# A change to a kernel

A Trainium2 kernel in raw Bass. Each change is traced through the code before it is run; then its result is given, and at the end why.

## The inputs

From the reference program:

~~~python
D_MODEL = 2048
BATCH = 1
SEQ = 256
DEPTH = 2
N_A_LAYERS = DEPTH // 2
N_B_LAYERS = DEPTH - N_A_LAYERS
SSM_WIDTH = D_MODEL // 2
SSM_GROUP = 16
SSM_GROUPS = SSM_WIDTH // SSM_GROUP
SSM_STATE = 64
DT_MIN = 0.001
DT_MAX = 0.1
N_HEADS = 16
HEAD_DIM = 128
N_KV_HEADS = 4
HEADS_PER_KV = N_HEADS // N_KV_HEADS
ATTN_WIDTH = N_HEADS * HEAD_DIM
KV_WIDTH = N_KV_HEADS * HEAD_DIM
N_BRANCH = 3
CMP_BLOCK = 32
CMP_STRIDE = 16
SEL_BLOCK = 64
N_SELECT = 16
WINDOW = 512
Q_BLOCK = 64
B_IN_WIDTH = ATTN_WIDTH * (1 + N_BRANCH) + N_BRANCH * N_HEADS
LN_EPS = 1e-5
DEEPNORM_ALPHA = (2 * DEPTH) ** 0.25
DEEPNORM_BETA = (8 * DEPTH) ** -0.25
MASK_VALUE = -1e30
FORCE_SCORE = 1e6
DEPTH_2 = 1
DIFF_WIDTH = D_MODEL // 2
SB_WIDTH = D_MODEL - DIFF_WIDTH
DIFF_QK_DIM = 64
DIFF_V_DIM = 2 * DIFF_QK_DIM
DIFF_HEADS = DIFF_WIDTH // DIFF_V_DIM
SB_HEAD_DIM = 128
SB_HEADS = SB_WIDTH // SB_HEAD_DIM
D_FF = 4 * D_MODEL
ROPE_THETA = 500000.0
ROPE_FRACTION_DEN = 4
BLOCK_Q = 128
def setup_inputs(seed=0):
    out = dict(first_inputs(seed))
    for name, value in second_inputs(seed + 1).items():
        if name != "x":
            out[name + "_2"] = value
    return out
def setup_inputs(seed=0):
    import zlib
    import numpy as np
    out = dict(_drawn_inputs(seed))
    spreads = {}
    factors = {'a_lam_re': 64.0,
     'a_b_re': 3.596,
     'a_b_im': 3.661,
     'a_c_re': 3.674,
     'a_c_im': 3.496,
     'a_b_glu': 38.178,
     'cmp_pos_k': 61.542,
     'cmp_pos_v': 8.0,
     'lambda_q1_2': 8.0,
     'lambda_k1_2': 8.0}
    for name, (base, spread) in spreads.items():
        noise = np.random.default_rng([zlib.crc32(name.encode()), seed]).standard_normal(out[name].shape)
        drawn = base * np.exp(spread * noise) if base else spread * noise
        out[name] = jnp.asarray(drawn.astype(out[name].dtype))
    for name, factor in factors.items():
        out[name] = (out[name] * factor).astype(out[name].dtype)
    return out
~~~

## The kernel

This version passes the check below. Parts that the changes do not touch are left out, as marked.

~~~python
import math
import numpy as np
import concourse.bass as bass
from concourse import mybir
F32 = mybir.dt.float32
F32R = mybir.dt.float32r
ALU = mybir.AluOpType
ACT = mybir.ActivationFunctionType
AX_X = mybir.AxisListType.X
P = 128
TOK = 256
NT = TOK // P
# ... lines 13 to 20 left out
NST = 32
PH, NB = 4, TOK // 4
QST = NST // 4
# ... lines 24 to 62 left out
    def wait(self, value=None):
# ... lines 64 to 67 left out
_CONST = {}
# ... lines 69 to 75 left out
def constants():
    c = np.zeros((P, CONST_W), np.float32)
    def put(name, value):
        at, width = _CONST[name]
        c[:, at:at + width] = value.reshape(P, width)
# ... lines 81 to 103 left out
def build(nc, ins, out):
# ... lines 105 to 108 left out
    def at(name, shape, dt, offset):
        return nc.alloc_sbuf_tensor_at(name, shape, dt, offset=offset)
# ... lines 111 to 113 left out
    RAW = at("raw", [P, SLOTS, 2, COLS], F32, base)
    WHL = at("w_high_low", [P, 2, SPLIT, 2, COLS], F32R, base + 32 * K1)
    WH, WL = (WHL[:, part, :, :, :] for part in range(2))
    XX = at("x_high_low", [P, KT, 2, TOK], F32R, base + 64 * K1)
    XH, XL = (XX[:, :, part, :] for part in range(2))
    X = at("x_rows", [P, NT, DM], F32, base + 96 * K1)
    HH = at("h_high", [P, KT, TOK], F32R, base + 112 * K1)
    HL = at("h_low", [P, KT, TOK], F32R, base + 128 * K1)
    placed = {}
    def region(start, limit):
        place = [start]
        def take(name, shape, dt=F32):
            size = int(np.prod(shape[1:])) * 4
            t = at(name, shape, dt, base + place[0])
            placed[name] = base + place[0]
# ... lines 129 to 132 left out
    END = 207 * K1 + 500
# ... lines 134 to 138 left out
    def const(name):
        a, w = _CONST[name]
        return CST[:, a:a + w]
    ID = const("ident")
    ID_R = small("ident_rounded", [P, P], F32R)
    STATS = at("ln_stats", [P, NT, 4, 6], F32, placed["param_rows"])
    CS = at("chunk_squares", [P, NT, 4], F32, placed["param_rows"] + 256)
    MV = small("mean_var", [P, NT, 2])
    LDT = at("log_dt_rows", [P, 2], F32, placed["mean_var"])
    RSTD = small("rstd", [P, 8])
    MHALF = small("minus_half", [P, 8])
    TINY = small("tiny", [P, 2])
    MS = small("mean_squares", [P, 8])
    HNC = small("head_gains", [P, 2])
    ssm = region(157 * K1, END)
    UT = ssm("u_cols", [P, CB, PH, NB])
    YT = ssm("y_cols", [P, CB, TOK])
    ZT = ssm("z_cols", [P, CB, TOK])
# ... lines 157 to 169 stand in the diff
    CXC = at("c_powers_compact", [P, 3, 2, QST, 16], F32, placed["z_cols"])
    BASE = at("rotation_base", [P, 2, NST, 16], F32, placed["transposed_tmp"])
    XF = [at("x_cols0", [P, KT // 2, TOK], F32, placed["u_cols"]), at("x_cols1", [P, KT // 2, TOK], F32, base + 112 * K1)]
    CX = [at(f"c_powers{i}", [P, PH, 2, QST, 2, 16], F32, base + (96 + 8 * i) * K1) for i in range(2)]
    GL = at("g_low", [P, CB, TOK], F32R, base + 96 * K1)
    core = region(112 * K1, 144 * K1)
    BT = core("b_rows", [P, QST, 2, P])
    BU = core("block_inputs", [P, 2, QST, NB])
    T1 = core("products_a", [P, 2, QST * NB])
    T2 = core("products_b", [P, 2, QST * NB])
    BB = core("b_powers", [P, 2, QST, PH, 2, 16])
    CC = core("c_compact", [P, 2, NST, 16])
    kv = region(157 * K1, END)
    KS = kv("k_slc_cols", [P, KVH, TOK])
    KW = kv("k_win_cols", [P, KVH, TOK])
    VS = kv("v_slc_rows", [P, NT, COLS])
    VW = kv("v_win_rows", [P, NT, COLS])
    KC = kv("k_cmp_cols", [P, 16, KVH])
# ... lines 188 to 191 left out
    KVC = at("kv_cmp", [P, 2, 2, CSTRIDE, TOK // CSTRIDE, 2, KVH], F32R, base + 112 * K1)
# ... lines 193 to 209 left out
    GT = at("gate_cols", [P, TOK], F32, placed["probs"])
    GW = at("gate_w", [P, KT, GATES], F32, base + kv_end)
    GWS = [at("gate_w_high", [P, KT, GATES], F32R, base + kv_end + 3 * K1),
           at("gate_w_low", [P, KT, GATES], F32R, base + kv_end + 6 * K1)]
    HN = at("normed_rows", [P, NT, DM], F32, base + 173 * K1)
    GB2 = at("gain_bias", [P, 2, DM], F32, base + 181 * K1)
    SQR = at("row_squares_out", [P, COLS], F32, base + 203 * K1)
# ... lines 217 to 226 left out
    SA, SB, SC = (at(f"stick_{x}", [P, 2, 384], F32, placed[y]) for x, y in zip("abc", ("probs_first", "probs_second", "mixed_cols")))
# ... lines 228 to 233 left out
    RD = at("root_diagonals", [P, NT, P], F32, placed["rotary_tmp"])
    LAM4 = at("lambda_rows", [P, 4, 64], F32, base + 206 * K1)
    LSM = at("lambda_small", [P, 8], F32, base + 207 * K1)
# ... lines 237 to 243 left out
    PAIRS = ACC + BANKS
# ... lines 245 to 247 left out
    slot_used = sem("slot_used")
    acc_free = sem("acc_free")
    act_part = sem("act_part")
# ... lines 251 to 267 left out
    zeroed = sem("zeroed")
    glu_bias = sem("glu_bias")
    ring_full, ring_read = sem("ring_full"), sem("ring_read")
    bb_ready, cx_first, cx_ready = sem("bb_ready"), sem("cx_first"), sem("cx_ready")
    bb_spread, cx_spread = sem("bb_spread"), sem("cx_spread")
    diag_ready, decay_ready = sem("diag_ready"), sem("decay_ready")
    inputs_read, scanned = sem("inputs_read"), sem("scanned")
# ... lines 275 to 315 left out
    def bu_fill(q, ri):
        return q_fill(q + 1) - 3 + ri
# ... lines 318 to 321 left out
    def _(sp):
# ... lines 323 to 341 left out
        for s in range(SLOTS):
            slot(U_AIN, s, rows_cols(A_IN, 2 * P * s, 0))
            if s in (1, 3, 4):
                x_piece(1 + (1, 3, 4).index(s))
# ... lines 346 to 411 left out
    def _(pe):
# ... lines 413 to 454 left out
        def tile_turn(first, n, rows=0):
            t, b = divmod(n, 4)
            if t:
                pe.wait_ge(tr_tmp, first + PORTIONS.index((0, 4 * b, 4)) + 1)
# ... lines 459 to 472 left out
        def transposes(first, rows, ready=None, i0=0, i1=8):
# ... lines 474 to 510 left out
        def c_turn(n):
# ... lines 512 to 516 left out
            for ri in range(2):
                for cb in range(4):
                    for w in range(2):
                        pick = ID.rearrange("p (s w c) -> p s w c", w=2, c=16)[:, :, w, :]
                        o = bank[64 * w:64 * w + 64, (4 * ri + cb) * 64:(4 * ri + cb + 1) * 64].rearrange("p (s c) -> p s c", c=16)
                        ins_ = nc.tensor.matmul(o, CN[:, ri, 4 * n + cb, :], pick, start=True, stop=True)
# ... lines 523 to 531 left out
        def u_turn():
            bank = ring(u_fill())
            pe.wait_ge(acc_free, 1)
            for st in range(QST):
                s4 = st % 4
                for k in range(PH):
                    ins_ = nc.tensor.matmul(bank[32 * k:32 * k + 32, st * NB:(st + 1) * NB], ID[:, 32 * s4:32 * s4 + 32],
                                            UT[:, st // 4, PH - 1 - k, :], start=True, stop=True)
            ins_.then_inc(ring_full, 1)
        def bu(q):
# ... lines 542 to 544 left out
            else:
                pe.wait_ge(ring_read, u_fill() + 1)
            for ri in range(2):
                bank = ring(bu_fill(q, ri))
                for st in range(QST):
                    ins_ = nc.tensor.matmul(bank[:, st * NB:(st + 1) * NB], BT[:, st, ri, :], UP[q % 2][:, st, :],
                                            start=True, stop=True)
                ins_.then_inc(ring_full, 1)
        def taps(q):
            pe.wait_ge(cx_first, q + 1)
            pe.wait_ge(cx_spread, q + 1)
            bank = ring(tap_fill(q))
            for cb in range(2):
                for s4 in range(4):
                    st = 4 * cb + s4
                    for ri in range(2):
                        cols = BB[:, ri, st, 0, :, :].rearrange("p w c -> p (w c)")
                        o = bank[32 * s4:32 * s4 + 32, 96 * cb:96 * cb + 96].rearrange("p (d c) -> p d c", d=3)
# ... lines 563 to 568 stand in the diff
            y_ = BK[3].rearrange("p (b t) -> p b t", b=2)
            for cb in range(2):
                nc.tensor.matmul(y_[:, cb, :], DG[:, cb, :], UT[:, 2 * q + cb, :, :].rearrange("p i n -> p (i n)"),
                                 start=cb == 0, stop=False, skip_group_check=True)
            pe.wait_ge(ring_read, tap_fill(q) + 1)
            for cb in range(2):
                for d in range(3):
                    ins_ = nc.tensor.matmul(y_[:, cb, d * NB:3 * NB], KD[:, cb, d, :],
                                            UT[:, 2 * q + cb, 0:3 - d, :].rearrange("p i n -> p (i n)"),
                                            start=False, stop=False, skip_group_check=True)
            ins_.then_inc(taps_done, 1)
        def y(q):
            pe.wait_ge(hs_ready, q + 1)
            y_ = BK[3].rearrange("p (b t) -> p b t", b=2)
            for cb in range(2):
                for i in range(PH):
                    for ri in range(2):
                        for s4 in range(4):
                            st = 4 * cb + s4
                            late = i < PH - 1
                            ins_ = nc.tensor.matmul(y_[32 * s4:32 * s4 + 32, cb, i * NB + late:(i + 1) * NB],
                                                    CX[q % 2][:, i + 1 if late else 0, ri, st, :, :].rearrange("p w c -> p (w c)"),
                                                    H[:, ri, st, 0:NB - late], start=False, stop=ri == 1, skip_group_check=True)
            ins_.then_inc(y_full, 1)
        def beside(tau):
            if tau == 0:
                x_turn(1)
                params_turn(1)
            if tau == 2:
                x_turn(2)
            if tau == 3:
                x_turn(3)
            if tau == 7:
                c_turn(0)
                c_turn(1)
            if tau == 9:
                b_turn(0)
                u_turn()
            if tau == 10:
# ... lines 608 to 613 stand in the diff
                bu(1)
            if tau == 17:
                y(0)
            if tau == 18:
                taps(1)
            if tau == 21:
                b_turn(2)
            if tau == 22:
                bu(2)
            if tau == 23:
                y(1)
            if tau == 24:
                taps(2)
            if tau == 27:
                b_turn(3)
            if tau == 28:
                bu(3)
            if tau == 29:
# ... lines 632 to 637 stand in the diff
            beside(s)
        pe.wait_ge(split_done, TR_X + 8)
        for au in range(1, 4):
            gemm(U_AIN + au, G_AIN + au, "cols", extras=lambda s, au=au: beside(SLOTS * au + s))
        for n, (c, k) in enumerate(GLU_ORDER):
            if k == 0:
                pe.wait_ge(acc_free, G_GLU + c - 1)
            pe.wait_ge(h_ready, k + 1)
            tick(SLOTS * U_GLU + n, n, "cols", (G_GLU + c) % 2, 2 * k, k == 0, k == 3, HH, GL)
            if n == 2:
                y(3)
        for c in range(3):
            gemm(U_AOUT + c // 2, G_AOUT + c, "rows", HH, HL, s0=4 * (c % 2), s1=4 * (c % 2) + 4, kt0=CB,
                 ready=lambda s, c=c: pe.wait_ge(h_ready, 4 + s + 1) if c == 0 else None)
        pe.wait_ge(acc_free, G_AOUT + 2)
        tiles_apart(U_AOUT + 1, (G_AOUT + 3) % 2, CB, True, HH, HL)
        for n in range(6):
            if n == 4:
# ... lines 656 to 803 left out
        def diff_scores(n):
            h = n % 4
            if h == 0:
                pe.wait_ge(acc_free, G_QKV + 6 * (n // 4) + 3)
                pe.wait_ge(rot_done, 4 * (n // 4) + 4)
                pe.wait_ge(zeroed, 7)
# ... lines 810 to 923 left out
        def wide(unit, free, pairs, ready=None, extras=None):
            for s in range(SLOTS):
# ... lines 926 to 929 left out
                for m in range(4):
                    if s == 0 and m % 2 == 0:
                        pe.wait_ge(acc_free, free[m // 2])
                    both = PAIRS[pairs[m // 2]][:, m % 2, :]
                    for j in range(2):
                        nc.tensor.matmul(both, WH[:, k, j, m * P:(m + 1) * P], XX[:, 2 * s + j, :, :].rearrange("p c t -> p (c t)"),
                                         start=s == 0 and j == 0, stop=False, skip_group_check=True)
                    for j in range(2):
                        ins_ = nc.tensor.matmul(both[:, 0:TOK], WL[:, k, j, m * P:(m + 1) * P], XH[:, 2 * s + j, :],
# ... lines 939 to 961 left out
    def _(act):
# ... lines 963 to 1012 left out
        def c_copy(n):
            bank = filled(C_FILL + n)
            for ri in range(2):
                ins_ = nc.scalar.activation(CC[:, ri, 16 * n:16 * n + 16, :].rearrange("p s c -> p (s c)"),
                                            bank[:, 256 * ri:256 * ri + 256], ACT.Copy, scale=-1.0 if ri else 1.0)
            ins_.then_inc(ring_read, 1)
        def c_spread(q):
            act.wait_ge(ring_read, C_FILL + q // 2 + 1)
            if q < 2:
                act.wait_ge(zeroed, 5)
# ... lines 1023 to 1028 left out
        def b_spread(q):
# ... lines 1030 to 1032 left out
            else:
                act.wait_ge(zeroed, 1)
# ... lines 1035 to 1039 left out
        def c_powers_spread(q):
            act.wait_ge(cx_ready, q + 1)
            for w in range(2):
                h = slice(64 * w, 64 * w + 64)
                ins_ = nc.scalar.activation(CX[q % 2][h, 1:4, :, :, w, :].rearrange("p k r s c -> p (k r s) c"),
                                            CXC[h, :, :, :, :].rearrange("p k r s c -> p (k r s) c"), ACT.Copy)
            ins_.then_inc(cx_spread, 1)
# ... lines 1047 to 1055 left out
        def bu_copy(q):
            if q:
                act.wait_ge(inputs_read, q)
            for ri in range(2):
                bank = filled(bu_fill(q, ri))
                nc.scalar.activation(BU[:, ri, :, :].rearrange("p s n -> p (s n)"), bank[:, :], ACT.Copy).then_inc(ring_read, 1)
        def taps_copy(q):
            bank = filled(tap_fill(q))
            if q:
                act.wait_ge(taps_done, q)
            else:
                act.wait_ge(zeroed, 2)
            for s4 in range(4):
                h = slice(32 * s4, 32 * s4 + 32)
                dst = KD.rearrange("p b d c -> p (b d) c")[h, :, 32 * s4:32 * s4 + 32]
                ins_ = nc.scalar.activation(dst, bank[h, 0:192].rearrange("p (a c) -> p a c", c=32), ACT.Copy)
            ins_.then_inc(ring_read, 1)
        def diagonals(q):
            if q:
                act.wait_ge(taps_done, q)
            for cb in range(2):
# ... lines 1077 to 1085 stand in the diff
            if au == 0:
                act.wait_ge(split_done, TR_X + 8)
            for b in range(2):
                ins_ = nc.scalar.activation(UT[:, 4 * au + 2 * b:4 * au + 2 * b + 2, :, :].rearrange("p m i n -> p (m i n)"),
                                            ACC[au][:, b, :], ACT.Copy)
            ins_.then_inc(acc_free, 1)
        def z_epilogue(zu):
            for b in range(2):
                if b == 0:
                    done(SLOTS * (zu + 3))
                nc.scalar.activation(ZT[:, 4 * zu + 2 * b:4 * zu + 2 * b + 2, :].rearrange("p m t -> p (m t)"),
                                     ACC[zu][:, b, :], ACT.Tanh, scale=0.5).then_inc(act_part, 1)
        def gelu(q):
            act.wait_ge(y_full, q + 1)
            nc.scalar.activation(YT[:, 2 * q:2 * q + 2, :].rearrange("p m t -> p (m t)"), BK[3][:, :], ACT.Gelu_apprx_tanh).then_inc(gelu_done, 1)
        def beside(tau):
            if tau == 0:
                params_copy(1, 1)
                act.wait_ge(params_done, 1)
                nc.scalar.activation(SP[:, 0, :], PT[:, 1, 64:96], ACT.Exp).then_inc(tab_act, 1)
                x_cols(2, 4)
                params_copy(2, 0)
                rounded(0, 2)
            if tau == 1:
                act.wait_ge(tab_dve, 1)
                nc.scalar.activation(SP[:, 1, :], SP[:, 3, :], ACT.Exp)
                nc.scalar.activation(SP[:, 6, :], SP[:, 3, :], ACT.Exp, scale=float(PH)).then_inc(tab_act, 1)
            if tau == 2:
                act.wait_ge(tab_dve, 2)
                nc.scalar.activation(SP[:, 4:6, :], SP[:, 4:6, :], ACT.Sin, scale=SINK).then_inc(tab_act, 1)
                rounded(2, 4)
                x_cols(4, 6)
            if tau == 3:
                x_cols(6, 8)
                rounded(4, 6)
            if tau == 4:
                rounded(6, 8)
            if tau == 6:
                act.wait_ge(params_done, 2)
                diagonals(0)
# ... lines 1126 to 1132 stand in the diff
            if tau == 7:
                c_copy(0)
                c_copy(1)
                c_spread(0)
                c_spread(1)
            if tau == 8:
                u_copy(0)
                b_spread(0)
            if tau == 9:
                b_copy(0)
                u_turned()
            if tau == 10:
                c_powers_spread(0)
                bu_copy(0)
            if tau == 11:
                taps_copy(0)
                diagonals(1)
            if tau == 13:
                b_spread(1)
            if tau == 15:
                b_copy(1)
# ... lines 1154 to 1164 stand in the diff
            if tau == 19:
                b_spread(2)
            if tau == 21:
# ... lines 1168 to 1178 stand in the diff
            if tau == 25:
                b_spread(3)
            if tau == 27:
# ... lines 1182 to 1193 stand in the diff
                high(0)
            beside(tau)
        z_epilogue(1)
        assert seen[0] == 4 * SLOTS + LEAD, seen[0]
        high(0, 2)
        gelu(3)
        high(0, 3)
        for c in range(2):
            if c:
                high(0, 2)
            done(SLOTS * U_GLU + (6, 8)[c])
            for m in range(4):
                bias = PT[:, 0, 72 + 4 * c + m:73 + 4 * c + m]
                if c == 0 and m == 0:
                    act.wait_ge(glu_bias, 1)
                nc.scalar.activation(ACC[c][:, m // 2, (m % 2) * TOK:(m % 2 + 1) * TOK], ACC[c][:, m // 2, (m % 2) * TOK:(m % 2 + 1) * TOK],
                                     ACT.Tanh, scale=0.5, bias=bias).then_inc(act_part, 1)
        high(0)
# ... lines 1212 to 1243 left out
        unit(first=lambda: kvc_high(0))
        unit(first=lambda: kvc_high(1))
        unit(first=lambda: half_copy(U_KV + 2, G_KV + 2, flat(KS[:, 0:2, :])))
# ... lines 1247 to 1258 left out
        unit(first=lambda: (half_copy(U_KV + 4, G_KV + 3, VS[:, 0, :]), comp_rows()), extras=comp_hidden)
        unit(first=lambda: half_copy(U_KV + 5, G_KV + 4, flat(KW[:, 0:2, :])))
        unit(first=lambda: half_copy(U_KV + 6, G_KV + 5, VW[:, 0, :]))
# ... lines 1262 to 1492 left out
    def _(v):
        steps = Steps(v, dve_steps)
        seen = [SLOTS]
        V = nc.vector
        def low(base_, n=1):
            for _ in range(n):
# ... lines 1499 to 1502 left out
                V.tensor_tensor(WL[:, k, :, :], RAW[:, p % SLOTS, :, :], WH[:, k, :, :].bitcast(F32), ALU.subtract).then_inc(
# ... lines 1504 to 1522 left out
        def split(high, low_, src, sem_=None):
# ... lines 1524 to 1526 left out
            V.tensor_tensor(low_, src, f32(high), ALU.subtract).then_inc(sem_ or split_done, 1)
        def rounding_left(i0, i1):
            for i in range(i0, i1):
                v.wait_ge(xh_ready, i + 1)
                V.tensor_tensor(XL[:, 2 * i:2 * i + 2, :], XF[i // 4][:, 2 * i % 8:2 * i % 8 + 2, :],
                                f32(XH[:, 2 * i:2 * i + 2, :]), ALU.subtract).then_inc(split_done, 1)
        def split_turned(first, i0=0, i1=8):
# ... lines 1534 to 1537 left out
        V.tensor_copy(PR[64:96, 1, :].rearrange("s (w p) -> s w p", w=2), LDT[64:96, :].unsqueeze(2).to_broadcast([32, 2, 64])).then_inc(rows_set, 1)
        TT = lambda o, a, b, op: steps.link(V.tensor_tensor(o, a, b, op))
        TS = lambda o, a, s1, s2, o1, o2: steps.link(V.tensor_scalar(o, a, s1, s2, o1, o2))
        dt, mag, theta, red, w2_ = (SP[:, i, :] for i in (0, 1, 2, 8, 9))
        lr, li = PT[:, 1, 0:32], PT[:, 1, 32:64]
        r_, rh, rl = SP[:, 10, :], SP[:, 12, :], SP[:, 14, :]
        cr, ci, inv, t0, t1, less = (SP[:, i, :] for i in (8, 9, 11, 13, 15, 7))
        def angles():
            v.wait_ge(tab_act, 1)
            V.tensor_tensor(SP[:, 3, :], lr, dt, ALU.mult).then_inc(tab_dve, 1)
            TT(theta, li, dt, ALU.mult)
# ... lines 1549 to 1556 left out
            TT(rl, r_, rh, ALU.subtract)
        def turns(whole, high, low_, sin_, cos_):
            TS(sin_, whole, MAGIC, -MAGIC, ALU.add, ALU.add)
            TT(sin_, high, sin_, ALU.subtract)
            TT(sin_, sin_, low_, ALU.add)
            TS(cos_, whole, 0.25, MAGIC, ALU.add, ALU.add)
            TS(cos_, cos_, -MAGIC, -0.25, ALU.add, ALU.add)
            TT(cos_, high, cos_, ALU.subtract)
            TT(cos_, cos_, low_, ALU.add)
            TS(cos_, cos_, 0.5, -0.5, ALU.min, ALU.max)
            V.tensor_scalar(sin_, sin_, 0.5, -0.5, ALU.min, ALU.max).then_inc(tab_dve, 1)
        def base_products():
            wide = [P, NST, 16]
            for o, f in ((BASE[:, 0, :, :], r_), (T1[:, 0, :].rearrange("p (s a) -> p s a", a=16), rh),
                         (T1[:, 1, :].rearrange("p (s a) -> p s a", a=16), rl)):
                TT(o, f.unsqueeze(2).to_broadcast(wide), const("steps").unsqueeze(1).to_broadcast(wide), ALU.mult)
        def base_turns():
            turns(BASE[:, 0, :, :], T1[:, 0, :].rearrange("p (s a) -> p s a", a=16), T1[:, 1, :].rearrange("p (s a) -> p s a", a=16),
                  BASE[:, 1, :, :], BASE[:, 0, :, :])
        def factors():
            TT(t0, lr, lr, ALU.mult)
            TT(t1, li, li, ALU.mult)
            TT(t0, t0, t1, ALU.add)
            steps.link(V.reciprocal(inv, t0))
            v.wait_ge(tab_act, 3)
            TT(AK[:, 1, 0, :], SP[:, 5, :], mag, ALU.mult)
            TT(AK[:, 1, 1, :], SP[:, 4, :], mag, ALU.mult)
            ar, ai = AK[:, 1, 0, :], AK[:, 1, 1, :]
            TS(less, ar, -1.0, None, ALU.add, ALU.bypass)
            TT(t0, less, lr, ALU.mult)
            TT(t1, ai, li, ALU.mult)
            TT(t0, t0, t1, ALU.add)
            TT(COEF[:, 0, 0, :], t0, inv, ALU.mult)
            TT(t0, ai, lr, ALU.mult)
            TT(t1, less, li, ALU.mult)
            TT(t0, t0, t1, ALU.subtract)
            TT(COEF[:, 0, 1, :], t0, inv, ALU.mult)
        def complex_times(out, a, b, n):
            wide = [P, n, 2, NST]
            steps.inc(V.tensor_tensor(PW[:, 0, 0:n, :, :], a, b[:, 0, :].unsqueeze(1).unsqueeze(1).to_broadcast(wide), ALU.mult))
            TT(PW[:, 1, 0:n, :, :], a, b[:, 1, :].unsqueeze(1).unsqueeze(1).to_broadcast(wide), ALU.mult)
            steps.inc(V.tensor_tensor(out[:, :, 0, :], PW[:, 0, 0:n, 0, :], PW[:, 1, 0:n, 1, :], ALU.subtract))
            TT(out[:, :, 1, :], PW[:, 0, 0:n, 1, :], PW[:, 1, 0:n, 0, :], ALU.add)
# ... lines 1600 to 1603 left out
        def b_powers(q, ri):
            st = slice(8 * q, 8 * q + 8)
            wide = [P, PH, QST, 16]
            if ri == 0:
# ... lines 1608 to 1611 left out
            f = [COEF[:, :, i, st].unsqueeze(3).to_broadcast(wide) for i in range(2)]
            b = [BN[:, i, st, :].unsqueeze(1).to_broadcast(wide) for i in range(2)]
            m = [T2[:, i, :].rearrange("p (k s c) -> p k s c", k=PH, c=16) for i in range(2)]
            steps.inc(V.tensor_tensor(m[0], f[0], b[ri], ALU.mult))
            TT(m[1], f[1], b[1 - ri], ALU.mult)
            ins_ = V.tensor_tensor(BBC[:, ri, :, :, :].rearrange("p s k c -> p k s c"), m[0], m[1], ALU.add if ri else ALU.subtract)
            if ri:
# ... lines 1619 to 1622 left out
        def c_powers(q, ri):
            st = slice(8 * q, 8 * q + 8)
            wide = [P, 3, QST, 16]
            if ri == 0:
                v.wait_ge(ring_read, C_FILL + q // 2 + 1)
                if q:
                    v.wait_ge(cx_spread, q)
            a = [AK[:, 1:4, i, st].unsqueeze(3).to_broadcast(wide) for i in range(2)]
            c = [CC[:, i, st, :].unsqueeze(1).to_broadcast(wide) for i in range(2)]
            m = [T2[:, i, 0:384].rearrange("p (k s c) -> p k s c", k=3, c=16) for i in range(2)]
            steps.inc(V.tensor_tensor(m[0], a[0], c[ri], ALU.mult))
            TT(m[1], a[1], c[1 - ri], ALU.mult)
            ins_ = V.tensor_tensor(CXC[:, :, ri, :, :], m[0], m[1], ALU.subtract if ri else ALU.add)
            if ri:
                ins_.then_inc(cx_ready, 1)
                v.wait_ge(cx_ready, q + 1)
            else:
                steps.link(ins_)
        def rotations(q, i):
            wide = [P, QST, 8, 8]
            st = slice(8 * q, 8 * q + 8)
            if q == 0 and i == 0:
                v.wait_ge(tab_act, 4)
            coarse = [BASE[:, j, st, 8:16].unsqueeze(3).to_broadcast(wide) for j in range(2)]
            fine = [BASE[:, j, st, 0:8].unsqueeze(2).to_broadcast(wide) for j in range(2)]
# ... lines 1648 to 1660 stand in the diff
            if i == 1:
                V.tensor_tensor(T2[:, :, :], sin_, wide2(BU)[:, ::-1, :], ALU.mult).then_inc(inputs_read, 1)
            if i == 2:
                steps.wait()
                v.wait_ge(inputs_read, q + 1)
                steps.inc(V.tensor_tensor(T1[:, 0, :], T1[:, 0, :], T2[:, 0, :], ALU.add))
                steps.link(V.tensor_tensor(T1[:, 1, :], T1[:, 1, :], T2[:, 1, :], ALU.subtract))
# ... lines 1668 to 1680 stand in the diff
                steps.inc(V.tensor_tensor(T1[:, :, :], cos_, T2[:, :, :], ALU.mult))
            if i == 1:
                if q:
                    v.wait_ge(y_full, q)
                steps.inc(V.tensor_tensor(wide2(H), sin_, T2[:, ::-1, :], ALU.mult))
            if i == 2:
                steps.wait()
                steps.inc(V.tensor_tensor(wide2(H)[:, 0, :], T1[:, 0, :], wide2(H)[:, 0, :], ALU.subtract))
                V.tensor_tensor(wide2(H)[:, 1, :], T1[:, 1, :], wide2(H)[:, 1, :], ALU.add).then_inc(hs_ready, 1)
                v.wait_ge(hs_ready, q + 1)
        def inputs(q):
            for i in range(3):
                turn_inputs(q, i)
        def states(q):
            scan(q)
            turn_states(q, 0)
        def states_end(q):
            turn_states(q, 1)
            turn_states(q, 2)
        def z_epilogue(zu):
            for b in range(2):
                part()
                zt = flat(ZT[:, 4 * zu + 2 * b:4 * zu + 2 * b + 2, :])
                ins_ = V.scalar_tensor_tensor(zt, zt, 1.0, ACC[zu][:, b, :], ALU.add, ALU.mult)
                if b:
                    ins_.then_inc(acc_free, 1)
                else:
                    steps.inc(ins_)
        def y_split(q):
            v.wait_ge(gelu_done, q + 1)
            if q < 3:
                v.wait_ge(y_full, 3)
            split(HH[:, 2 * q:2 * q + 2, :], GL[:, 2 * q:2 * q + 2, :], YT[:, 2 * q:2 * q + 2, :], h_ready)
        def beside(tau):
            if tau == 0:
                angles()
            if tau == 1:
                turns(r_, rh, rl, SP[:, 4, :], SP[:, 5, :])
                rounding_left(0, 2)
            if tau == 2:
                v.wait_ge(const_in, 16)
                base_products()
            if tau == 3:
                base_turns()
                rounding_left(2, 4)
            if tau == 4:
                factors()
                rounding_left(4, 8)
            if tau == 5:
                powers()
            if tau == 6:
                b_powers(0, 0)
            if tau == 7:
                b_powers(0, 1)
            if tau == 8:
                c_powers(0, 0)
                c_powers(0, 1)
            if tau == 9:
# ... lines 1739 to 1766 stand in the diff
            if tau == 13:
                v.wait_ge(params_done, 2)
                V.tensor_scalar(PT[:, 0, 72:80], PT[:, 0, 72:80], 0.5, None, ALU.mult, ALU.bypass).then_inc(glu_bias, 1)
                v.wait_ge(const_rest, 16)
                steps.inc(V.tensor_copy(ID_R[:, :], const("ident")))
        for tau in range(4 * SLOTS):
            if tau + LEAD >= seen[0]:
                low(0)
# ... lines 1775 to 1781 stand in the diff
        y_split(3)
        low(0, 3)
        for k in range(0, 8, 2):
            g_, z_ = flat(YT[:, k:k + 2, :]), flat(ZT[:, k:k + 2, :])
            steps.inc(V.scalar_tensor_tensor(g_, g_, 0.25, z_, ALU.mult, ALU.mult))
        steps.wait()
        for c in range(2):
            for b in range(2):
                part()
                part()
                g_ = flat(YT[:, 4 * c + 2 * b:4 * c + 2 * b + 2, :])
                ins_ = V.scalar_tensor_tensor(g_, ACC[c][:, b, :], 1.0, g_, ALU.add, ALU.mult)
                if b:
                    ins_.then_inc(acc_free, 1)
                    v.wait_ge(acc_free, G_GLU + c + 1)
                else:
                    steps.link(ins_)
# ... lines 1799 to 1835 left out
        def tile_normed(t, c):
            xr = X[:, t, c * COLS:(c + 1) * COLS]
            V.tensor_scalar(xr, xr, MV[:, t, 0:1], RSTD[:, t:t + 1], ALU.subtract, ALU.mult).then_inc(tile_rows, 1)
# ... lines 1839 to 1882 left out
        def kvc_add(n):
            pos = (PT[:, 0, 80:112], PT[:, 1, 96:128])[n]
            v.wait_ge(slot_used, SLOTS * (U_KV + n + 1))
            for k in range(4):
                b, half = divmod(k, 2)
                shift = pos[:, CSTRIDE * half:CSTRIDE * (half + 1)].unsqueeze(1).unsqueeze(1).to_broadcast([P, 2, TOK // CSTRIDE, CSTRIDE])
                V.tensor_tensor(kv_pieces(KVS[:, 4 * n + k, :]), kv_pieces(ACC[(G_KV + n) % 2][:, b, :]), shift,
                                ALU.add).then_inc(kv_added if k < 3 else acc_free, 1)
        def kvc_low(n, k):
# ... lines 1892 to 1898 left out
            ins_ = V.tensor_tensor(lo_, kv_pieces(KVS[:, 4 * n + k, :]), f32(hi_), ALU.subtract)
# ... lines 1900 to 1906 left out
        unit(first=lambda: kvc_add(0), extras=kvc_lows(0))
        unit(first=lambda: kvc_add(1), extras=kvc_lows(1))
        unit(first=lambda: half_copy(U_KV + 2, G_KV + 2, flat(KS[:, 2:4, :])))
        unit()
        unit(first=lambda: half_copy(U_KV + 4, G_KV + 3, VS[:, 1, :]))
        def compressed(s):
# ... lines 1913 to 1920 left out
            if s == 4:
# ... lines 1922 to 1924 left out
                V.tensor_tensor(GWS[1][:, :, :], GW[:, :, :], f32(GWS[0][:, :, :]), ALU.subtract).then_inc(gate_split, 1)
        unit(first=lambda: half_copy(U_KV + 5, G_KV + 4, flat(KW[:, 2:4, :])), extras=compressed)
        unit(first=lambda: half_copy(U_KV + 6, G_KV + 5, VW[:, 1, :]))
# ... lines 1928 to 1945 left out
        def group(g, more, base_):
            def maxima(n):
                v.wait_ge(s_full, g * 10 + (n + 1))
                if n < 2:
                    c = CP[:, n, :, :]
                    bias = const("cmp_bias")[:, 16 * n:16 * n + 16].unsqueeze(1).to_broadcast([P, 4, 16])
                    steps.link(V.tensor_tensor(c, BK[n][:, 0:64].rearrange("p (h n) -> p h n", h=4), bias, ALU.add))
                    steps.link(V.tensor_reduce(NM[:, n, 0:4], c, AX_X, ALU.max))
                    V.tensor_tensor(c, c, NM[:, n, 0:4].unsqueeze(2).to_broadcast([P, 4, 16]), ALU.subtract).then_inc(nm_ready, 1)
# ... lines 1955 to 1986 left out
            def z_epilogue(j):
                v.wait_ge(o_read, g * 10 + (2, 6, 10)[j])
                for t in range(NT):
                    v.wait_ge(z_tanh, g * 6 + (2 * j + t + 1))
                    z_ = ZB[:, t, :]
                    ins_ = V.scalar_tensor_tensor(z_, z_, 1.0, ACC[(1 + j) % 2][:, t, :], ALU.add, ALU.mult)
                    if t:
                        ins_.then_inc(acc_free, 1)
                        v.wait_ge(acc_free, g * 4 + (G_NSA + 2 + j))
                    else:
                        steps.link(ins_)
                if j == 0:
                    V.tensor_tensor(YB[:, :, :], ZB[:, :, :], OB[:, 0, :, :], ALU.mult).then_inc(z_used, 1)
                    return
                steps.link(V.tensor_tensor(ZB[:, :, :], ZB[:, :, :], OB[:, j, :, :], ALU.mult))
                v.wait_ge(z_used, g * 3 + j)
                ins_ = V.tensor_tensor(YB[:, :, :], YB[:, :, :], ZB[:, :, :], ALU.add)
                ins_.then_inc(z_used, 1)
                if j == 2:
                    v.wait_ge(z_used, g * 3 + 3)
                    V.tensor_copy(TINY[:, 0:1], TINY[:, 1:2]).then_inc(rows_ready, 1)
            for j in range(3 + more):
                def beside(s, j=j):
# ... lines 2010 to 2016 left out
                    if i == 12:
                        z_epilogue(0)
                unit(base_, first=(lambda j=j: z_epilogue(j - 1)) if j > 1 else None, extras=beside)
            if more:
                q_epilogue(g, g + (parts[0] + 1))
            else:
                z_epilogue(2)
# ... lines 2024 to 2082 left out
        def lambdas():
            v.wait_ge(lam_act, 1)
            steps.link(V.tensor_tensor(LSM[:, 2:3], LSM[:, 1:2], LSM[:, 0:1], ALU.subtract))
# ... lines 2086 to 2088 left out
        def rotary(n, b):
# ... lines 2090 to 2093 left out
            steps.inc(V.tensor_tensor(RT[:, :, :], RT[:, :, :], const("sin").unsqueeze(1).to_broadcast(wide), ALU.mult))
            steps.link(V.tensor_tensor(d, d, const("cos").unsqueeze(1).to_broadcast(wide), ALU.mult))
# ... lines 2096 to 2108 left out
        def qkv_epilogue(n):
# ... lines 2110 to 2118 left out
            for b in range(2):
                dst = (SQ if kind == 3 else SK)[:, 2 * b:2 * b + 2, :]
                ins_ = V.scalar_tensor_tensor(dst, ACC[(G_QKV + n) % 2][:, b, :].rearrange("p (m t) -> p m t", m=2),
                                              HD ** -0.5 if kind == 3 else 1.0, RR[:, :].unsqueeze(1).to_broadcast([P, 2, TOK]),
# ... lines 2123 to 2145 left out
        def second_stage(kind, j, i):
            for h in range(4):
# ... lines 2148 to 2179 left out
                else:
                    if j and i == 4 * h + 8:
                        mean_square(order)
                    if i == 4 * h:
# ... lines 2184 to 2187 left out
                        V.scalar_tensor_tensor(a, b, 2.0, s_, ALU.mult, ALU.subtract).then_inc(sb_abs, 1)
                        if j and h >= 2:
                            normed(order - 2)
                    if i == 4 * h + 1:
                        a, b, c = SA[:, r, :], SB[:, r, :], SC[:, r, :]
                        v.wait_ge(sb_act, 3 * n + 2)
                        steps.link(V.tensor_tensor(b, b, a, ALU.subtract))
                        steps.link(V.tensor_tensor(c, b, BK[0][:, 0:384], ALU.subtract))
                        V.tensor_tensor(diagonal(c), diagonal(c), const("strict").unsqueeze(1).to_broadcast([P, 2, P]),
# ... lines 2197 to 2207 left out
        for n in range(12):
            j, kind = divmod(n, 6)
            def beside(s, n=n, j=j, kind=kind):
# ... lines 2211 to 2229 left out
                if (n, s) in ROTARY_AT:
                    rotary(*divmod(ROTARY_AT.index((n, s)), 2))
# ... lines 2232 to 2238 left out
        def gained_left(chunk):
            for i in (2 * chunk, 2 * chunk + 1):
                v.wait_ge(tr_tmp, TR_H2 + i + 1)
                for j in range(2):
                    kt = 2 * i + j
                    ins_ = V.scalar_tensor_tensor(XL[:, kt, :], BK[i % 4][:, j * TOK:(j + 1) * TOK], PT[:, 0, 48 + kt:49 + kt],
                                                  f32(XH[:, kt, :]), ALU.mult, ALU.subtract)
# ... lines 2246 to 2267 left out
        def hidden(q, j):
            for b in range(2):
                v.wait_ge(hid_part, q * 8 + (2 * j + b + 1))
                both = PAIRS[b if j % 2 == 0 else 2 + b].rearrange("p m (c t) -> p m c t", c=2)
                sum_ = SUM[:, b, :].rearrange("p (m t) -> p m t", m=2)
                ins_ = V.tensor_tensor(sum_, sum_, both[:, :, 0, :], ALU.add)
# ... lines 2274 to 2286 left out
            for b in range(2):
                kt = 4 * j + 2 * b
                v.wait_ge(hid_high, q * 8 + (2 * j + b + 1))
                V.tensor_tensor(flat(HL[:, kt:kt + 2, :]), HID[:, b, :], f32(flat(HH[:, kt:kt + 2, :])), ALU.subtract).then_inc(h_ready, 1)
# ... lines 2291 to 2336 left out
        for t in range(NT):
            last_tile(t)
    @block.gpsimd
    def _(pool):
        GP = nc.gpsimd
        steps = Steps(pool, pool_steps)
        GP.memset(PR[:, 0, :], 0.0).then_inc(pool_steps, 1)
        pool.wait_ge(pool_steps, 1)
        tiles = lambda w: w.rearrange("(k p) -> k p", p=P)
        rows = [(PR[0:16, 0, :], tiles(ins["ln_g"][0])), (PR[16:32, 0, :], tiles(ins["ln_b"][0])),
                (PR[32:48, 0, :], tiles(ins["ln1_2"][0])), (PR[48:64, 0, :], tiles(ins["ln2_2"][0])),
                (PR[64:72, 0, :], tiles(ins["a_d"][0])), (PR[72:80, 0, :], tiles(ins["a_b_glu"][0])),
                (PR[80:112, 0, :], ins["cmp_pos_k"])]
        assert len(rows) == PARAM_DMAS
        for dst, src in rows:
            pool.dma_start(dst, src).then_inc(params_in, 16)
        for i, name in enumerate(("diff_head_norm_2", "sb_head_norm_2")):
# ... lines 2354 to 2360 stand in the diff
        def rsqrt(n, t0=0, t1=NT):
            pool.wait_ge(ms_rows, n)
            GP.tensor_tensor(RSTD[:, t0:t1], MS[:, t0:t1], MHALF[:, t0:t1], ALU.pow).then_inc(rstd_rows, 1)
        def gains(dst, name, layer, cols):
            src = ins[name][layer] if layer is not None else ins[name]
            return dst, src[cols].partition_broadcast(P)
        pool.wait_ge(h_ready, 8)
        pool.wait_ge(y_full, 4)
        for i, name in enumerate(("cmp_w2_k", "cmp_w2_v")):
            pool.dma_start(W2[:, i, :], ins[name]).then_inc(kvp_in, 16)
        for half in range(2):
            cols = slice(half * DM // 2, (half + 1) * DM // 2)
            if half:
                pool.wait_ge(pool_steps, steps.n)
            for i, name in enumerate(("ln_g", "ln_b")):
                pool.dma_start(GB[:, i, :], ins[name][0][cols].partition_broadcast(P)).then_inc(gain_in, 16)
            if half == 0:
# ... lines 2378 to 2383 left out
            for n in range(4):
# ... lines 2385 to 2387 left out
                steps.link(GP.tensor_tensor(xr, xr, GB[:, 0, part_], ALU.mult))
                pool.wait_ge(slot_used, U_KV * SLOTS + 5 + 16 * half + 4 * n)
                ins_ = GP.tensor_tensor(xr, xr, GB[:, 1, part_], ALU.add)
# ... lines 2391 to 2402 left out
        for m in range(2):
            GP.memset(DK[64 - 64 * m:128 - 64 * m, m, :, :], 0.0).then_inc(zeroed, 1)
            pool.wait_ge(zeroed, 6 + m)
# ... lines 2406 to 2410 left out
        def head_rsqrt(order):
            pool.wait_ge(ms_dve, order + 1)
            r = order % 2
            GP.tensor_tensor(SM[:, r, 20:22], SM[:, r, 18:20], MHALF[:, 0:2], ALU.pow).then_inc(r_pool, 1)
        def second_stage(kind, j, i):
            for h in range(4):
# ... lines 2417 to 2421 left out
                else:
                    if j and i == 4 * h + 8:
                        head_rsqrt(order)
                    if i == 4 * h + 5:
                        pool.wait_ge(sb_act, 3 * n + 3)
                        d = SA[:, n % 2, :].rearrange("p (b q) -> p b q", b=3)[:, 0:3:2, :]
                        GP.tensor_tensor(d, d, const("strict").unsqueeze(1).to_broadcast([P, 2, P]), ALU.mult).then_inc(f_pool, 1)
# ... lines 2429 to 2458 left out
~~~

## The check

Each version is built for the chip and then run in the instruction-level simulator with its race detector on. The run must end, and the outputs must be finite and agree with the reference within bounds. A version can fail by a data race, a semaphore race, a deadlock, NaN or inf, wrong values, a read of memory that it has not written, or a refusal by the build. The simulator fills memory that was never written with NaN and refuses most reads of bytes that still belong to an earlier tile.

## Change 1, to the kernel above

~~~diff
--- before.py
+++ after.py
@@ -157,13 +157,16 @@
     BN = ssm("b_natural", [P, 2, NST, 16])
     RO = ssm("rotations", [P, 2, QST, NB])
     H = ssm("states", [P, 2, QST, NB])
-    DECAY = ssm("decay", [P, 2, QST, NB])
+    DECAY = ssm("decay", [P, QST, NB])
+    RO_SIN = ssm("rotations_sin1", [P, QST, NB])
     KD = ssm("tap_blocks", [P, 2, 3, P])
     DG = ssm("skip_diagonals", [P, 2, P])
     SP = ssm("ssm_params", [P, 16, NST])
     AK = ssm("a_powers", [P, 4, 2, NST])
     COEF = ssm("b_factors", [P, 4, 2, NST])
-    PW = ssm("power_tmp", [P, 2, 3, 2, NST])
+    RO_COS = ssm("rotations_cos1", [P, QST, NB])
+    PW = at("power_tmp", [P, 2, 3, 2, NST], F32, placed["rotations_cos1"])
+    ROT = [(RO[:, 0, :, :], RO[:, 1, :, :]), (RO_COS[:, :, :], RO_SIN[:, :, :])]
     CN = at("c_natural", [P, 2, CB, 64], F32, placed["y_cols"])
     UP = [at(f"u_phases{i}", [P, QST, NB], F32, placed["y_cols"] + (4 + 2 * i) * K1) for i in range(2)]
     BBC = at("b_powers_compact", [P, 2, QST, PH, 16], F32, placed["z_cols"] + 4 * K1)
@@ -563,6 +566,7 @@
                         ins_ = nc.tensor.matmul(o, cols, CX[q % 2][:, 0:3, ri, st, :, :].rearrange("p d w c -> p d (w c)"),
                                                 start=ri == 0, stop=ri == 1)
             ins_.then_inc(ring_full, 1)
+        def inside(q):
             pe.wait_ge(diag_ready, q + 1)
             if q:
                 pe.wait_ge(gelu_done, q)
@@ -608,6 +612,8 @@
                 bu(0)
             if tau == 11:
                 taps(0)
+            if tau in (12, 19, 25):
+                inside((12, 19, 25).index(tau))
             if tau == 15:
                 b_turn(1)
             if tau == 16:
@@ -632,6 +638,7 @@
                 y(2)
             if tau == 30:
                 taps(3)
+                inside(3)
         params_turn(0)
         for s in range(SLOTS):
             whole_tick(s)
@@ -1077,9 +1084,9 @@
                 ins_ = nc.scalar.activation(DG[:, cb, :], ID, ACT.Copy, scale=PT[:, 0, 64 + 2 * q + cb:65 + 2 * q + cb])
             ins_.then_inc(diag_ready, 1)
         def decay(q):
-            if q >= 2:
-                act.wait_ge(scanned, q - 1)
-            nc.scalar.activation(DECAY[:, q % 2, :, 1:NB], SP[:, 6, 8 * q:8 * q + 8].unsqueeze(2).to_broadcast([P, QST, NB - 1]),
+            if q:
+                act.wait_ge(scanned, q)
+            nc.scalar.activation(DECAY[:, :, 1:NB], SP[:, 6, 8 * q:8 * q + 8].unsqueeze(2).to_broadcast([P, QST, NB - 1]),
                                  ACT.Copy).then_inc(decay_ready, 1)
         def u_copy(au):
             done(SLOTS * (au + 1))
@@ -1126,7 +1133,6 @@
                 act.wait_ge(zeroed, 3)
                 act.wait_ge(tab_act, 2)
                 decay(0)
-                decay(1)
             if tau == 5:
                 act.wait_ge(tab_dve, 3)
                 nc.scalar.activation(BASE[:, :, :, :], BASE[:, :, :, :], ACT.Sin, scale=SINK).then_inc(tab_act, 1)
@@ -1154,11 +1160,11 @@
             if tau == 16:
                 u_copy(1)
                 bu_copy(1)
+                c_powers_spread(1)
             if tau == 17:
-                c_powers_spread(1)
                 gelu(0)
                 c_spread(2)
-                decay(2)
+                decay(1)
             if tau == 18:
                 taps_copy(1)
                 diagonals(2)
@@ -1168,11 +1174,11 @@
                 b_copy(2)
             if tau == 22:
                 bu_copy(2)
+                c_powers_spread(2)
             if tau == 23:
-                c_powers_spread(2)
                 gelu(1)
                 c_spread(3)
-                decay(3)
+                decay(2)
             if tau == 24:
                 taps_copy(2)
                 diagonals(3)
@@ -1182,12 +1188,13 @@
                 b_copy(3)
             if tau == 28:
                 bu_copy(3)
+                decay(3)
+                c_powers_spread(3)
+                z_epilogue(0)
             if tau == 29:
-                c_powers_spread(3)
                 gelu(2)
             if tau == 30:
                 taps_copy(3)
-                z_epilogue(0)
         for tau in range(4 * SLOTS):
             p = tau + LEAD
             if p >= seen[0]:
@@ -1648,13 +1655,13 @@
             m = [T2[:, j, :].rearrange("p (s a b) -> p s a b", a=8, b=8) for j in range(2)]
             steps.inc(V.tensor_tensor(m[0], coarse[0], fine[i], ALU.mult))
             TT(m[1], coarse[1], fine[1 - i], ALU.mult)
-            TT(RO[:, i, :, :].rearrange("p s (a b) -> p s a b", a=8), m[0], m[1], ALU.add if i else ALU.subtract)
-        both = [P, 2, QST * NB]
-        cos_ = RO[:, 0, :, :].rearrange("p s n -> p (s n)").unsqueeze(1).to_broadcast(both)
-        sin_ = RO[:, 1, :, :].rearrange("p s n -> p (s n)").unsqueeze(1).to_broadcast(both)
+            TT(ROT[q % 2][i].rearrange("p s (a b) -> p s a b", a=8), m[0], m[1], ALU.add if i else ALU.subtract)
+        def turning(q):
+            return [x.rearrange("p s n -> p (s n)").unsqueeze(1).to_broadcast([P, 2, QST * NB]) for x in ROT[q % 2]]
         def wide2(x):
             return x.rearrange("p r s n -> p r (s n)")
         def turn_inputs(q, i):
+            cos_, sin_ = turning(q)
             if i == 0:
                 v.wait_ge(ring_read, bu_fill(q, 1) + 1)
                 steps.inc(V.tensor_tensor(T1[:, :, :], cos_, wide2(BU), ALU.mult))
@@ -1668,13 +1675,14 @@
         def scan(q):
             v.wait_ge(decay_ready, q + 1)
             for ri in range(2):
-                ins_ = V.tensor_tensor_scan(T2[:, ri, :], DECAY[:, q % 2, :, :].rearrange("p s n -> p (s n)"), T1[:, ri, :],
+                ins_ = V.tensor_tensor_scan(T2[:, ri, :], DECAY[:, :, :].rearrange("p s n -> p (s n)"), T1[:, ri, :],
                                             0.0, ALU.mult, ALU.add)
                 if ri:
                     ins_.then_inc(scanned, 1)
                 else:
                     steps.inc(ins_)
         def turn_states(q, i):
+            cos_, sin_ = turning(q)
             if i == 0:
                 steps.wait()
                 v.wait_ge(scanned, q + 1)
@@ -1739,28 +1747,29 @@
                 rotations(0, 0)
             if tau == 10:
                 rotations(0, 1)
-            if tau == 31:
+            if tau == 30:
                 z_epilogue(0)
-                y_split(1)
+            if tau in (11, 16, 22):
+                rotations((11, 16, 22).index(tau) + 1, 0)
+            if tau in (11, 17, 23):
+                rotations((11, 17, 23).index(tau) + 1, 1)
             for q in range(4):
-                first = 12 + 6 * q
-                if tau == first - 2 and q:
-                    c_powers(q, 0)
-                    c_powers(q, 1)
-                if tau == first - 1 and q:
-                    rotations(q, 0)
-                    rotations(q, 1)
+                first = 12 + 6 * q - (q == 3)
                 if tau == first:
                     if q < 3:
                         b_powers(q + 1, 0)
                         b_powers(q + 1, 1)
                     inputs(q)
-                if tau == first + 2 or (q == 3 and tau == first + 1):
+                if tau == first + 1 and q < 3:
+                    c_powers(q + 1, 0)
+                    c_powers(q + 1, 1)
+                if tau == first + 2 - (q == 3):
                     states(q)
-                if tau == first + 3:
+                if tau == first + 3 - (q == 3):
                     states_end(q)
-            if tau == 30:
+            if tau == 31:
                 y_split(0)
+                y_split(1)
             if tau == 6:
                 steps.inc(V.memset(MHALF[:, :], -0.5))
                 steps.inc(V.memset(TINY[:, :], 0.0))
@@ -1775,7 +1784,6 @@
             beside(tau)
         assert seen[0] == 4 * SLOTS + LEAD, seen[0]
         y_split(2)
-        states_end(3)
         low(0)
         z_epilogue(1)
         low(0)
@@ -2354,7 +2362,7 @@
             pool.dma_start(HNC[:, i:i + 1], ins[name][0].rearrange("(p o) -> p o", o=1)).then_inc(hn_in, 16)
         GP.memset(BB[:, :, :, :, :, :], 0.0).then_inc(zeroed, 1)
         GP.memset(KD[:, :, :, :], 0.0).then_inc(zeroed, 1)
-        GP.memset(DECAY[:, :, :, 0:1], 0.0).then_inc(zeroed, 1)
+        GP.memset(DECAY[:, :, 0:1], 0.0).then_inc(zeroed, 1)
         pool.wait_ge(tr_full, TR_X + 8)
         for i in range(2):
             GP.memset(CX[i][:, :, :, :, :, :], 0.0).then_inc(zeroed, 1)
~~~

### Trace

1. The hunks, in order.
- Layout: `DECAY` becomes `[P, QST, NB]`; `RO_SIN` follows it; `RO_COS` is new; `PW` becomes an alias of `RO_COS`; `ROT` pairs the two rotation buffers.
- PE: `taps` is cut in two. `inside(q)` (BK[3], `diag_ready`, `gelu_done`, `taps_done`) runs at tau 12, 19, 25, 30.
- ACT: `decay(q)` uses one buffer and waits `scanned >= q`, at tau 6, 17, 23, 28. `c_powers_spread` 1 to 3 move to 16, 22, 28, and `z_epilogue(0)` to 28.
- DVE: `rotations` 1 to 3 run at 11, 16/17, 22/23, and `c_powers` 1 to 3 at 13, 19, 25. The q = 3 chain runs at 29, 30, 31; `z_epilogue(0)` at 30; `y_split(0)` and `y_split(1)` at 31; the later `states_end(3)` goes.
- Pool: the memset of column 0 takes the new shape.

2. Space, in bytes, from 157K. u, y and z take 3 x 8192; `BN`, `RO` and `H` 3 x 4096; `DECAY` and `RO_SIN` 2 x 2048; `KD` 3072; `DG` 1024; `SP` 2048; `AK` 1024; `COEF` 1024; `RO_COS` 2048. The sum is 51200 = 50K, so the region ends at 207K, below `END = 207 * K1 + 500`. It fits by 500 bytes.

3. Does `PW` inside `RO_COS` collide? `PW` is 2*3*2*32*4 = 1536 of 2048 bytes. Its printed use is `complex_times`, reached from `powers()` at tau 5, whose last read goes through `TT`, hence `steps.link`. `RO_COS` is first written at tau 11 on the same engine. Nothing printed reads `PW` after that.
`LAM4` at 206K overlaps the tail, but belongs to the second stage. The pool's printed later loads stand behind `pool.wait_ge(y_full, 4)`, which follows every use of `ROT`. Other loads are left out and cannot be judged.

4. Rotation buffers. q = 0 and 2 use `RO`; q = 1 and 3 use `RO_COS`/`RO_SIN`. All 8 x 64 elements are written through the (a b) view, so no unwritten value is read.
`rotations(2, 0)` at 16 overwrites `RO`, last read by `states_end(0)` at 15, which ends with `v.wait_ge(hs_ready, q + 1)`. `rotations(3, 0)` at 22 follows `states_end(1)` at 21. Both are closed.

5. `T1` and `T2`. At tau 12 `inputs(0)` ends with `T1` live and `T2` free, after a link. `c_powers(1)` at 13 uses `T2[:, i, 0:384]` and waits `cx_ready`; the scan at 14 then rewrites `T2`, and `states_end(0)` at 15 reads it. Rotations at 16/17 and 22/23 fall between `states_end` and the next `inputs`. For q = 3, inputs are at 29, the scan at 30 and the end at 31, with no c-powers among them. The scratch never holds two live values.

6. Single `DECAY`. `scan(0)` at DVE 14 raises `scanned` to 1; `decay(1)` at ACT 17 waits for 1 and raises `decay_ready` to 2; `scan(1)` at 20 waits for 2. Next come `decay(2)` at 23 after `scan(1)`, and `decay(3)` at 28 after `scan(2)` at 26, ahead of `scan(3)` at 30. Column 0 is zeroed once; ACT waits `zeroed` 3 before `decay(0)`, and columns 1 to 63 alone are rewritten. Reader and writer alternate under semaphores.

7. Do the waits form a cycle? ACT 17 does `gelu(0)` first, needing `y_full` 1 from PE 17, hence `hs_ready` 1 from DVE 15, and DVE 15 does not need `decay(1)`. ACT 23 likewise needs `y(1)`, from DVE 21. ACT 28 needs `scanned` 3 (DVE 26) and `cx_ready` 4 (DVE 25). DVE 29 needs `bu_copy(3)`, the first item of ACT 28. DVE 30 needs `act_part` from ACT 28, which by then waits on nothing later than DVE 26. No cycle here.

8. `inside` one tick after `taps`. ACT 11 ends with `diagonals(1)`, waiting `taps_done >= 1`, now raised at PE 12. Can PE reach tick 12 while ACT stands in `beside(11)`? It needs the high half for tick 12, made at tau 12 - LEAD. The value of `LEAD` is left out.
It can be bounded. After the loop ACT makes 1... the next step counts this properly.

9. Count for `LEAD`, correcting step 8's start. Before `done(SLOTS * U_GLU + 6)` the printed ACT lines give `high(0, 2)` and `high(0, 3)`: five ticks beyond the loop. Six GLU ticks must be consumed, so the passing code needs LEAD >= 1. DVE agrees: `low(0)`, `low(0)`, `low(0, 3)` precede the `part()` that depends on it.
With LEAD >= 1, tick 12 is split by ACT 11 and DVE 11 before their `beside` calls. The same holds for ACT 18 (`diagonals(2)`, PE 19) and ACT 24 (`diagonals(3)`, PE 25). DVE 18 and 24 run `low` before any wait on ACT in `beside`. `inside(1)` itself needs `taps_copy(1)` and `gelu(0)`, both issued earlier on ACT. No deadlock.

10. BK[3]. `inside(q)` opens with `start=cb == 0` after `gelu_done >= q`, so the previous `gelu` has read the bank. Ticks and ring turns between `inside(0)` at 12 and `y(0)` at 17 are those that already stood between tau 11 and 17. `y(q)` still follows `inside(q)`: 12/17, 19/23, 25/29, 30/GLU n = 2.

11. `CX` rewritten earlier. `c_powers_spread(1)` at 16 writes CX[1], which has had no reader; `c_spread(1)` waited `zeroed` 5. `c_powers_spread(2)` at 22 overwrites CX[0], read by `taps(0)` and `y(0)`; `gelu(0)` at ACT 17 waited `y_full` 1. `c_powers_spread(3)` at 28 overwrites CX[1] after `gelu(1)` at 23 waited `y_full` 2. `CXC` is protected by `v.wait_ge(cx_spread, q)`: 1 from ACT 10, 2 from ACT 16, 3 from ACT 22.

12. `ZT` over `CXC`. `z_epilogue(0)` writes `ZT[:, 0:4]`, bytes 0 to 4095; `CXC` is bytes 0 to 3071 there. The Tanh now comes directly after `c_powers_spread(3)`, which reads `CXC`, with only `done(24)` between. Before, `taps_copy(3)` stood between, transitively behind `cx_spread`. Is this a race? Both are on ScalarE, and the Trainium skill's PSUM page calls that queue strict FIFO. The first streams its reads before the second streams its writes. The staleness the VectorE page warns about is a later read of an earlier write, not this direction. The skill does not say that a later write may overtake an earlier read, so the order stands, with some doubt about how a detector judges it. DVE's own `CXC` writes ended before `cx_ready` 4.

13. The end. `states_end(3)` at 31 waits `y_full` 3 before writing `H`; `y(2)` at PE 29 supplies it without needing DVE 31. `y_split(0)` and `y_split(1)` still wait `y_full` 3, which covers `GL` over CX[0] and `HH` over `BT`: `bu(3)` at PE 28 precedes `y(2)`, and matmuls complete in order. `acc_free` reaches 3 at DVE 30 and 4 after the loop, before GLU needs them. `y(3)` finds `hs_ready` 4 earlier than before.

14. Weighing. The riskiest new access is the Tanh into `ZT` over `CXC`; ScalarE's FIFO order closes it. Next is `diagonals` waiting on an `inside` one tick later, closed by LEAD >= 1. Single `DECAY` is closed by `act.wait_ge(scanned, q)`, and the space fits by 500 bytes. No fault is met, and the forecast is a pass.

Verdict before the run: it passes the check (chance of passing: 77 in 100).

### Result

The version failed with a data race.

~~~text
RaceCondition: Single-core race (core 0)
WRITE(z_cols_71) without proper synchronization with prior op READ(c_powers_compact_88) which is Activation instruction #141, but this WRITE is only synchronized with Activation instructions through #136.
Prior Instruction I-14774 : ACT Activation wait:S[cx_ready]>=4 out=[dt.float32@c_powers1_93_set+512:[[2048, 64], [32, 48], [1, 16]]] in=[dt.float32@c_powers_compact_88_set:[[768, 64], [1, 768]], 0, 1, 0] func=ActivationFunctionType.Copy 
Current Instruction I-14777 : ACT Activation wait:S[slot_used]>=24 out=[dt.float32@z_cols_71_set:[[2048, 128], [1, 512]]] in=[dt.float32@acc0_set:[[1024, 128], [1, 512]], 0, 0.5, 0] func=ActivationFunctionType.Tanh  update:S[act_part]++1
~~~

## Trying a fix

Step 12 of the trace met this pair and let ScalarE's queue order close it. The message names the `c_powers_compact` read waiting on `cx_ready` 4 and the `z_cols` Tanh waiting only on `slot_used` 24. A wait for `cx_spread` 4 between them is missing.

~~~diff
--- before.py
+++ after.py
@@ -1191,4 +1191,5 @@
                 decay(3)
                 c_powers_spread(3)
+                act.wait_ge(cx_spread, 4)
                 z_epilogue(0)
             if tau == 29:
~~~

The fourth `cx_spread` increment sits on the second copy of `c_powers_spread(3)`, so the wait orders both reads of `CXC` before either Tanh. It waits only on work already issued by ScalarE, so no cycle arises, and no count or space changes. The remaining risk is a second race in the moved rotations, scans or taps that this message hid; the printed waits seem to close those. Chance of passing: 87 in 100.

The patched version passed the check.

The run confirms that the one added wait closes the reported race, and the check found no second fault behind it; the patched version was not run on a chip. The patch cures the fault. It gives up only the overlap of the second spread copy with the first Tanh, and keeps all of the change. The same wait could stand inside `z_epilogue`, for `zu` equal to 0.

## Why change 1 failed

The checker does not accept ScalarE's issue order as ordering a later activation's write behind an earlier activation's read of the same bytes; this comes from the message.

In the passing kernel `taps_copy(3)` stood between. `taps(3)` does `pe.wait_ge(cx_spread, q + 1)` and then raises `ring_full`, for which `filled(tap_fill(q))` likely waits, so ACT learned that the spread was complete.

Harm on a chip is unsettled. The Trainium skill's PSUM page calls the ScalarE queue strict FIFO, while its page "ScalarE: Activation LUTs" has back-to-back ACTIVATEs overlapping by about 93 ns.

The trace in hindsight. Step 12 reached the exact pair, counted both byte ranges correctly, and even noted that `taps_copy(3)` had stood between, "transitively behind `cx_spread`". It then closed with "Both are on ScalarE, and the Trainium skill's PSUM page calls that queue strict FIFO" and concluded that "the order stands". That takes the order of issue for proof that the earlier reads are complete.

The printed code showed the gap: `ins_.then_inc(cx_spread, 1)` marks the end of the read, and the moved `z_epilogue` has only `done(SLOTS * (zu + 3))`, a wait for `slot_used`, before it writes. The DVE code also places same-engine waits around overwritten scratch, as in `v.wait_ge(hs_ready, q + 1)` after its own increment. The patched version adds a wait of that kind on ACT.

Step 14 repeats the closure as the reason for a pass. The sums in step 2 (51200 bytes) and in step 12 (bytes 0 to 4095 against 0 to 3071) hold.

To carry over. When a change moves a write closer behind an earlier read of the same bytes, aliased or not, on the same engine in raw Bass, look for a semaphore wait that proves the read complete. A FIFO queue does not supply it.
